# A change to a kernel

A Trainium2 kernel in raw Bass. Each change is traced through the code before it is run; then its result is given, and at the end why.

## The inputs

From the reference program:

~~~python
D_MODEL = 2048
BATCH = 1
SEQ = 256
DEPTH = 2
N_MIXERS = 4
DEEPNORM_ALPHA = (2.0 * DEPTH) ** 0.25
DEEPNORM_BETA = (8.0 * DEPTH) ** -0.25
LN_EPS = 1e-5
D_FF = 4 * D_MODEL
NEG_INF = -1e30
LRU_WIDTH = D_MODEL
LRU_BLOCKS = 8
LRU_BLOCK_W = LRU_WIDTH // LRU_BLOCKS
CONV_WIDTH = 4
LRU_C = 8.0
ATTN_HEAD_DIM = 128
ATTN_HEADS = D_MODEL // ATTN_HEAD_DIM
MOBA_BLOCK = 256
MOBA_TOPK = 3
MOBA_Q_CHUNK = 16
ROPE_THETA = 500000.0
ROPE_DIM = ATTN_HEAD_DIM // 4
RWKV_HEAD_DIM = 64
RWKV_HEADS = D_MODEL // RWKV_HEAD_DIM
RWKV_DECAY_LORA = 96
RWKV_AAA_LORA = 96
RWKV_GATE_LORA = 256
RWKV_LNX_EPS = 64e-5
POOL_WINDOWS = (2, 4, 8, 16)
POOL_GROUPS = len(POOL_WINDOWS)
POOL_GROUP_W = D_MODEL // POOL_GROUPS
kernel_name = "hybrid_rglru_moba_rwkv7_pool_deepnorm"
~~~

The reference program's inputs, by name, type and shape:

~~~text
x: float32 [1, 256, 2048]
ln_g: float32 [2, 2, 2048]
ln_b: float32 [2, 2, 2048]
mlp_w1: float32 [2, 2048, 8192]
mlp_w2: float32 [2, 8192, 2048]
rg_w_in: float32 [1, 2048, 4096]
rg_conv_w: float32 [1, 4, 2048]
rg_conv_b: float32 [1, 2048]
rg_gate_a_w: float32 [1, 8, 256, 256]
rg_gate_a_b: float32 [1, 8, 256]
rg_gate_x_w: float32 [1, 8, 256, 256]
rg_gate_x_b: float32 [1, 8, 256]
rg_lambda: float32 [1, 2048]
rg_w_out: float32 [1, 2048, 2048]
moba_w_qkv: float32 [1, 2048, 6144]
moba_w_out: float32 [1, 2048, 2048]
rwkv_mu: float32 [0, 6, 2048]
rwkv_w_rkv: float32 [0, 3, 2048, 2048]
rwkv_w0: float32 [0, 2048]
rwkv_w_w1: float32 [0, 2048, 96]
rwkv_w_w2: float32 [0, 96, 2048]
rwkv_a0: float32 [0, 2048]
rwkv_a_w1: float32 [0, 2048, 96]
rwkv_a_w2: float32 [0, 96, 2048]
rwkv_g_w1: float32 [0, 2048, 256]
rwkv_g_w2: float32 [0, 256, 2048]
rwkv_k_k: float32 [0, 2048]
rwkv_k_a: float32 [0, 2048]
rwkv_r_k: float32 [0, 32, 64]
rwkv_lnx_g: float32 [0, 2048]
rwkv_lnx_b: float32 [0, 2048]
rwkv_w_out: float32 [0, 2048, 2048]
pool_w: float32 [0, 4, 512, 512]
pool_scale: float32 [0, 2048]
~~~

## The kernel

This version passes the check below. Parts that the changes do not touch are left out, as marked.

~~~python
from contextlib import ExitStack
import numpy as np
import concourse.bass as bass
from concourse import mybir
F32 = mybir.dt.float32
F32R = mybir.dt.float32r
ALU = mybir.AluOpType
ACT = mybir.ActivationFunctionType
AX_X = mybir.AxisListType.X
P = 128
T = 256
D = 2048
NC = D // P
HALVES = T // P
GROUP = 4
NG = NC // GROUP
COLS = GROUP * P
KCH = 2
BLOCKS = NC // KCH
BLK = KCH * COLS
SPLITS = 4
AHEAD = 4
# ... lines 23 to 26 left out
CONV = 4
# ... lines 28 to 36 left out
B_G = B_GATES + BLOCKS
B_RO = B_G + NG * BLOCKS
B_MLP0 = B_RO + NG * BLOCKS
B_QKV = B_MLP0 + 2 * SLABS * NG * BLOCKS
B_MO = B_QKV + 3 * NG * BLOCKS
B_MLP1 = B_MO + NG * BLOCKS
B_END = B_MLP1 + 2 * SLABS * NG * BLOCKS
SLAB_BLOCKS = 2 * NG * BLOCKS
T_U, T_G, T_RO, T_MLP0, T_MO, T_MLP1 = 0, 4, 8, 12, 44, 48
R_X, R_CONV, R_RO, R_LN0, R_SQ0, R_LN1, R_ATT, R_LN2, R_SQ1 = 0, 8, 16, 24, 32, 64, 72, 80, 88
# ... lines 47 to 52 stand in the diff
                rope, out):
    with ExitStack() as ctx:
        def sb(name, shape, dt=F32):
            return ctx.enter_context(nc.sbuf_tensor(name, shape, dt))
        def sem(name):
            return ctx.enter_context(nc.semaphore(name))
        xin = sb("xin", [P, NC, 2, T], F32R)
        hid = sb("hid", [P, NC, 2, T], F32R)
        acc = sb("acc", [P, NC, T])
        f1 = sb("f1", [P, NC * T])
        f2 = sb("f2", [P, NC * T])
        f3 = sb("f3", [P, NC * T])
        e1 = sb("e1", [P, GROUP, T])
        e2 = sb("e2", [P, GROUP, T])
        wst = sb("wst", [P, BLOCKS, BLK])
        wh = sb("wh", [P, SPLITS, BLK], F32R)
        wl = sb("wl", [P, SPLITS, BLK], F32R)
        prm = sb("prm", [P, 256])
        ident = sb("ident", [P, P])
        eps = sb("eps", [P, 1])
        ones = sb("ones", [P, P])
        maskt = sb("maskt", [P, 3 * P])
        ropet = sb("ropet", [32, 2, T])
        small = sb("small", [P, 8, NC])
        stat = sb("stat", [P, 4, 8])
        ps = ctx.enter_context(nc.psum_tensor("ps", [P, 8, 512], F32))
        u3 = f1[:, :].rearrange("p (c t) -> p c t", t=T)
        r3 = f2[:, :].rearrange("p (c t) -> p c t", t=T)
        i3 = f3[:, :].rearrange("p (c t) -> p c t", t=T)
        qg = f1[:, 0:1024].rearrange("p (c t) -> p c t", t=T)
        kg = f1[:, 1024:2048].rearrange("p (c t) -> p c t", t=T)
        vg = f1[:, 2048:3072].rearrange("p (a n) -> p a n", a=HALVES)
        rot = f1[:, 3072:4096].rearrange("p (c t) -> p c t", t=T)
# ... lines 86 to 93 stand in the diff
        prm_loaded = sem("prm_loaded")
        wh_done = sem("wh_done")
        wl_done = sem("wl_done")
        mm_done = sem("mm_done")
        pair_ready = sem("pair_ready")
        psum_free = sem("psum_free")
        xt_done = sem("xt_done")
        xt_hi = sem("xt_hi")
# ... lines 102 to 121 left out
        prod_done = sem("prod_done")
        prod_hi = sem("prod_hi")
        acc_half = sem("acc_half")
        pool_sum = sem("pool_sum")
        acc_ready = sem("acc_ready")
        sq_hl = sem("sq_hl")
        sq_val = sem("sq_val")
        sq_hi = sem("sq_hi")
# ... lines 130 to 149 stand in the diff
        scores_done = sem("scores_done")
        att_link = sem("att_link")
        bias_ready = sem("bias_ready")
        exp_done = sem("exp_done")
        p_ready = sem("p_ready")
        v_stored = sem("v_stored")
        pt_done = sem("pt_done")
        pt_copied = sem("pt_copied")
        pv_done = sem("pv_done")
        pv_hi = sem("pv_hi")
        out_t = sem("out_t")
        out_copied = sem("out_copied")
# ... lines 162 to 169 stand in the diff
            return w.rearrange("(b k p) n -> b p k n", k=KCH, p=P)[:, :, :, bass.ds(first, COLS)]
        block = ctx.enter_context(nc.Block())
        @block.sync
        def _(sp):
            def load_block(src, kb, b):
                if b is not None:
                    sp.wait_ge(wl_done, b - (BLOCKS - 1))
                sp.dma_start(wst[:, kb, :].rearrange("p (k n) -> p k n", k=KCH), src)\
                  .then_inc(stage_full[kb], 16)
            def load_turn(w, col, b):
                col = sp.snap(col)
                src = cols_of(w, col)
                for kb in range(BLOCKS):
                    load_block(src[kb], kb, b + kb)
            w_in = rg_w_in[0]
            first = cols_of(w_in, D)
            x_tok = f1[:, :].rearrange("p (a n) -> p a n", a=HALVES)
            for kb in range(BLOCKS):
                if kb < NG:
                    sp.dma_start(x_tok[:, :, kb * COLS:(kb + 1) * COLS],
                                 x[0].rearrange("(a p) n -> p a n", p=P)[:, :, kb * COLS:(kb + 1) * COLS])\
                      .then_inc(x_loaded[kb], 16)
                load_block(first[kb], kb, None)
            with sp.Fori(1, NG) as t:
                load_turn(w_in, D + t * COLS, B_U + t * BLOCKS)
            for gb in range(BLOCKS):
                w = (rg_gate_a_w, rg_gate_x_w)[(gb // 2) % 2]
                n0 = (gb // 4) * 4 + (gb % 2) * 2
                sp.wait_ge(wl_done, B_GATES + gb - (BLOCKS - 1))
# ... lines 199 to 201 left out
            with sp.Fori(0, NG) as t:
                load_turn(w_in, t * COLS, B_G + t * BLOCKS)
            with sp.Fori(0, NG) as t:
                load_turn(rg_w_out[0], t * COLS, B_RO + t * BLOCKS)
            def load_mlp(layer, b0):
                with sp.Fori(0, SLABS) as s:
# ... lines 208 to 211 left out
                    with sp.Fori(0, NG) as t:
                        b = b0 + NG * BLOCKS + s * SLAB_BLOCKS + t * BLOCKS
                        slab = sp.snap(s + 0)
                        col = sp.snap(t * COLS)
                        for kb in range(BLOCKS):
                            src = w2[bass.ds(slab, 1), kb * KCH * P:(kb + 1) * KCH * P,
# ... lines 218 to 228 left out
            for g in range(NG):
                sp.wait_ge(out_copied, g + 1)
                sp.dma_start(out[0].rearrange("(a p) n -> p a n", p=P)[:, :, g * COLS:(g + 1) * COLS],
                             o3[:, :, g * COLS:(g + 1) * COLS]).then_inc(stored, 16)
            sp.wait_ge(stored, 16 * NG)
        @block.gpsimd
        def _(pool):
            pool.memset(ident[:, :], 0.0).then_inc(consts, 1)
            pool.memset(ones[:, :], 1.0 / D).then_inc(consts, 1)
            pool.memset(maskt[:, :], 0.0).then_inc(consts, 1)
            pool.wait_ge(consts, 3)
            pool.affine_select(out=ident[:, :], in_=ident[:, :], compare_op=ALU.not_equal, fill=1.0,
                               base=0, pattern=[[-1, P]], channel_multiplier=1).then_inc(consts, 1)
            for lo, base, n in ((0, 0, P), (P, P, 2 * P)):
                pool.affine_select(out=maskt[:, lo:lo + n], in_=maskt[:, lo:lo + n],
# ... lines 244 to 246 left out
            for g in range(NG):
                rows = slice(g * GROUP, (g + 1) * GROUP)
                if g >= 1:
                    pool.wait_ge(ui_ready, g)
                pool.tensor_tensor(e1[:, :, :], hid[:, rows, 0, :], hid[:, rows, 1, :], ALU.add)\
                    .then_inc(ui_sum, 1)
                pool.wait_ge(ui_sum, g + 1)
                pool.tensor_tensor(i3[:, rows, :], i3[:, rows, :], e1[:, :, :], ALU.mult)\
                    .then_inc(ui_ready, 1)
            for g in range(NG):
                rows = slice(g * GROUP, (g + 1) * GROUP)
                pool.wait_ge(rec_link, g + 1)
                pool.wait_ge(ui_ready, g + 1)
                pool.tensor_tensor(i3[:, rows, :], i3[:, rows, :], r3[:, rows, :], ALU.mult)\
                    .then_inc(b_ready, 1)
            def residual(use, ready):
                for g in range(NG):
                    rows = slice(g * GROUP, (g + 1) * GROUP)
                    pool.wait_ge(pair_ready, ready + 2 * g + 2)
                    pool.tensor_tensor(acc[:, rows, :], xin[:, rows, 0, :], xin[:, rows, 1, :],
                                       ALU.add).then_inc(pool_sum, 1)
# ... lines 268 to 300 stand in the diff
                    turn(src, j, b + j * BLOCKS, ready)
            def input_group(g):
                pe.wait_ge(x_loaded[g], 16)
                if g >= 2:
                    pe.wait_ge(pair_ready, 2 * (g - 1))
                for k in range(GROUP):
                    for h in range(HALVES):
                        c = g * GROUP + k
                        mm = pe.transpose(xt_bank(g)[:, k, h * P:(h + 1) * P],
                                          f1[:, h * D + c * P:h * D + (c + 1) * P], ident[:, :])
                mm.then_inc(xt_done, 1)
            def parameters():
                pe.wait_ge(prm_loaded, 16 * 8)
                pe.wait_ge(pair_ready, R_X + 6)
                for k in range(2):
                    mm = pe.transpose(ps[:, 4, k * P:(k + 1) * P], f2[:, k * P:(k + 1) * P], ident[:, :])
                mm.then_inc(prm_t, 1)
# ... lines 318 to 320 left out
            turn(xin, 0, B_U, R_X, {2: lambda: input_group(2), 4: lambda: input_group(3), 6: parameters})
            pe.wait_ge(prm_ready, 1)
            turn(xin, 1, B_U + BLOCKS, R_X)
            pair(xin, B_U + 2 * BLOCKS, R_X, T_U + 2)
            for gt in range(4):
                dst = banks(gt % 2)
                if gt < 2:
                    pe.wait_ge(psum_free, T_G + gt - 1)
                else:
                    pe.wait_ge(sig_done, gt - 1)
                pe.wait_ge(pair_ready, R_CONV + 4 * (gt // 2) + 4)
                for half in range(2):
                    gb = 2 * gt + half
                    pe.wait_ge(wl_done, B_GATES + gb + 1)
                    s = gb % SPLITS
                    for nl in range(2):
                        n = (gt // 2) * 4 + half * 2 + nl
                        for vc in range(2):
                            o = half * 4 + nl * 2 + vc
                            o_ap = dst[:, o // 2, (o % 2) * T:(o % 2 + 1) * T]
                            for kk in range(2):
                                w = slice((nl * 2 + kk) * LRU_W + vc * P, (nl * 2 + kk) * LRU_W + (vc + 1) * P)
                                c = 2 * n + kk
                                pe.matmul(o_ap, wh[:, s, w], hid[:, c, 0, :], start=(kk == 0), stop=False)
                                pe.matmul(o_ap, wh[:, s, w], hid[:, c, 1, :], start=False, stop=False)
                                mm = pe.matmul(o_ap, wl[:, s, w], hid[:, c, 0, :], start=False,
                                               stop=(kk == 1))
                    mm.then_inc(mm_done, 1)
            pe.wait_ge(sig_done, 3)
            with pe.Fori(0, NG // 2) as h:
                for j in range(2):
                    if j == 1:
                        pe.wait_ge(sig_done, 4)
                    pe.wait_ge(psum_free, h * 2 + (T_G + j - 1))
                    turn(xin, j, B_G + h * (2 * BLOCKS) + j * BLOCKS, R_X)
            def last_pair(src, b, ready, free, n):
                def shift():
# ... lines 358 to 376 stand in the diff
            def mlp(b0, ready_x, ready_h, free, n):
                def w1(s, slabs_blocks, slabs_turns):
                    with pe.Fori(0, NG // 2) as h:
                        pair(xin, b0 + slabs_blocks + h * (2 * BLOCKS), ready_x, free + slabs_turns + h * 2)
                with pe.Fori(0, SLABS - 1) as s:
                    w1(s, s * SLAB_BLOCKS, s * (2 * NG))
                    with pe.Fori(0, NG // 2) as h:
                        pair(hid, b0 + NG * BLOCKS + s * SLAB_BLOCKS + h * (2 * BLOCKS),
                             ready_h + s * (2 * NG), free + NG + s * (2 * NG) + h * 2)
# ... lines 386 to 388 left out
                free_out = free + NG + s * 2 * NG
                pair(hid, out, ready_h + s * (2 * NG), free_out)
                last_pair(hid, out + 2 * BLOCKS, ready_h + s * (2 * NG), free_out + 2, n)
            out_unit(B_RO, R_RO, T_RO, 0)
            mlp(B_MLP0, R_LN0, R_SQ0, T_MLP0, 1)
            with pe.Fori(0, NG // 2) as it:
                for j in range(2):
                    g = it * 2 + j
                    X, Y = banks(j), banks(1 - j)
                    b = B_QKV + it * (6 * BLOCKS) + j * (3 * BLOCKS)
                    turn(xin, j, b, R_LN1)
                    pe.wait_ge(pair_ready, it * 4 + (2 * j + R_ATT))
                    turn(xin, 1 - j, b + BLOCKS, R_LN1)
                    pe.wait_ge(qk_ready, it * 4 + 2 * j + 1)
                    for kb in range(BLOCKS):
                        if kb == BLOCKS // 2:
                            pe.wait_ge(qk_ready, it * 4 + 2 * j + 2)
                            for h in range(GROUP):
                                pe.matmul(Y[:, h, 0:P], qg[:, h, 0:P], kg[:, h, 0:P], start=True, stop=True)
                                mm = pe.matmul(Y[:, h, P:3 * P], qg[:, h, P:T], kg[:, h, :],
                                               start=True, stop=True)
                            mm.then_inc(scores_done, 1)
                        pe.wait_ge(wl_done, b + 2 * BLOCKS + kb + 1)
                        s = kb % SPLITS
                        for kk in range(KCH):
                            c = kb * KCH + kk
                            w = slice(kk * COLS, (kk + 1) * COLS)
                            for a in range(HALVES):
                                tok = slice(a * P, (a + 1) * P)
                                pe.matmul(X[:, a, :], xin[:, c, 0, tok], wh[:, s, w], start=(c == 0), stop=False)
                                pe.matmul(X[:, a, :], xin[:, c, 1, tok], wh[:, s, w], start=False, stop=False)
                                mm = pe.matmul(X[:, a, :], xin[:, c, 0, tok], wl[:, s, w], start=False,
                                               stop=(c == NC - 1))
                        mm.then_inc(mm_done, 1)
                    pe.wait_ge(p_ready, g + 1)
                    for h in range(GROUP):
                        for k in range(3):
                            mm = pe.transpose(Y[:, h, k * P:(k + 1) * P], prob[:, h, k * P:(k + 1) * P],
                                              ident[:, :])
                        mm.then_inc(pt_done, 1)
                    pe.wait_ge(v_stored, g + 1)
                    for h in range(GROUP):
                        pe.wait_ge(pt_copied, it * (2 * GROUP) + j * GROUP + h + 1)
                        o_ap = X[:, 2 + h // 2, (h % 2) * T:(h % 2 + 1) * T]
                        pe.matmul(o_ap, vg[:, 0, h * P:(h + 1) * P], probt[:, h, 0:2 * P],
                                  start=True, stop=False)
                        mm = pe.matmul(o_ap[:, P:T], vg[:, 1, h * P:(h + 1) * P], probt[:, h, 2 * P:3 * P],
                                       start=False, stop=True)
                    mm.then_inc(pv_done, 1)
            out_unit(B_MO, R_ATT, T_MO, 2)
# ... lines 439 to 452 stand in the diff
            for dst, n, src in ((f2[0:64, 0:P], 64, ln_g), (f2[64:128, 0:P], 64, ln_b)):
                act.dma_start(dst, src.rearrange("a b (c p) -> (a b c) p", p=P)).then_inc(prm_loaded, 16)
            act.dma_start(f2[0:64, P:2 * P], rg_conv_w.rearrange("l k (c p) -> (l k c) p", p=P))\
               .then_inc(prm_loaded, 16)
            act.dma_start(f2[64:80, P:2 * P], rg_conv_b.rearrange("l (c p) -> (l c) p", p=P))\
               .then_inc(prm_loaded, 16)
            act.dma_start(f2[80:96, P:2 * P], rg_gate_a_b.rearrange("l n (c p) -> (l n c) p", p=P))\
# ... lines 460 to 465 left out
            def split_hi(b, turn_no, off):
                kb = off % BLOCKS
                act.wait_ge(stage_full[kb], turn_no * 16 + 16 * (off // BLOCKS + 1))
                if not (isinstance(b, int) and b + off < SPLITS):
                    act.wait_ge(mm_done, b + (off - (SPLITS - 1)))
                act.activation(wh[:, off % SPLITS, :], wst[:, kb, :], ACT.Copy).then_inc(wh_done, 1)
            def splits(b, turn_no, lo=AHEAD, hi=AHEAD + BLOCKS):
                for off in range(lo, hi):
                    split_hi(b, turn_no, off)
            def take_hl(half, b, dst, done):
                act.wait_ge(mm_done, b + BLOCKS)
                act.activation(dst, banks(half)[:, :, T:2 * T], ACT.Copy).then_inc(done, 1)
            act.wait_ge(consts, 3)
            act.activation(eps[:, :], ones[:, 0:1], ACT.Copy, scale=LN_EPS * D).then_inc(eps_ready, 1)
            for g in range(NG):
                act.wait_ge(xt_done, g + 1)
                act.activation(xin[:, g * GROUP:(g + 1) * GROUP, 0, :], xt_bank(g), ACT.Copy).then_inc(xt_hi, 1)
                splits(0, 0, *FIRST[g])
            def conv_hi_part(g):
                act.wait_ge(conv_link, (g + 1) * CONV)
                act.activation(hid[:, g * GROUP:(g + 1) * GROUP, 0, :], e1[:, :, :], ACT.Copy)\
                   .then_inc(conv_hi, 1)
            for t in range(NG):
                b = B_U + t * BLOCKS
                splits(b, t, AHEAD, AHEAD + CONV)
                if t == 1:
                    act.wait_ge(sp_abs, 1)
                    act.activation(small[:, 1, :], small[:, 0, :], ACT.Exp, scale=-1.0).then_inc(sp_exp, 1)
# ... lines 494 to 498 left out
            for gt in range(4):
                splits(B_GATES, B_GATES // BLOCKS, AHEAD + 2 * gt, AHEAD + 2 * gt + 2)
                act.wait_ge(mm_done, B_GATES + 2 * gt + 2)
                dst, bias = ((r3, C_BA), (i3, C_BX))[gt % 2]
# ... lines 503 to 521 left out
            def gelu(g):
                act.wait_ge(psum_free, T_G + g + 1)
                act.activation(acc[:, g * GROUP:(g + 1) * GROUP, :], acc[:, g * GROUP:(g + 1) * GROUP, :],
                               ACT.Gelu_apprx_tanh).then_inc(gelu_done, 1)
            def product_hi(g):
                act.wait_ge(prod_done, g + 1)
                act.activation(hid[:, g * GROUP:(g + 1) * GROUP, 0, :], acc[:, g * GROUP:(g + 1) * GROUP, :],
                               ACT.Copy).then_inc(prod_hi, 1)
# ... lines 530 to 532 left out
            for t in range(NG):
                b, no = B_G + t * BLOCKS, B_G // BLOCKS + t
                off = AHEAD
                for k, (what, g) in enumerate(work[t]):
                    if t < 2 or k % 2 == 0:
                        splits(b, no, off, off + 2)
                        off += 2
                    what(g)
                splits(b, no, off, LATE)
                take_hl(t % 2, b, acc[:, t * GROUP:(t + 1) * GROUP, :], hl_copied)
                splits(b, no, LATE)
            gelu(NG - 1)
            product_hi(NG - 1)
            def last_pair(b, no, free, n, end=False):
                def square(g):
                    act.activation(squares[:, g * GROUP:(g + 1) * GROUP, :],
                                   acc[:, g * GROUP:(g + 1) * GROUP, :], ACT.Square).then_inc(ln_squared, 1)
                splits(b, no, AHEAD, BLOCKS)
                for g in range(2):
                    act.wait_ge(ln_centred, 2 * n + g + 1)
                    square(g)
                splits(b, no, BLOCKS)
                b, no = b + BLOCKS, no + 1
# ... lines 556 to 591 stand in the diff
            def copy_out(g):
                act.wait_ge(out_t, 2 * g + 2)
                act.activation(f2[:, :].rearrange("p (a n) -> p a n", a=HALVES)[:, :, g * COLS:(g + 1) * COLS],
                               banks(0)[:, 2 * (g % 2):2 * (g % 2) + 2, :], ACT.Copy).then_inc(out_copied, 1)
            def out_unit(b0, free, n):
                for j in range(2):
                    splits(b0 + j * BLOCKS, b0 // BLOCKS + j)
                last_pair(b0 + 2 * BLOCKS, b0 // BLOCKS + 2, free + 2, n)
            def mlp(b0, sq, free, n, end=False):
                def w1_turns(s, h):
                    for j in range(2):
                        b = b0 + s * SLAB_BLOCKS + h * (2 * BLOCKS) + j * BLOCKS
                        m = sq + s * NG + h * 2 + j
                        no = b0 // BLOCKS + s * (2 * NG) + h * 2 + j
                        splits(b, no, AHEAD, LATE)
                        take_hl(j, b, e1[:, :, :], sq_hl)
                        splits(b, no, LATE)
                        act.wait_ge(sq_val, m + 1)
                        rows = bass.ds(h * (2 * GROUP) + j * GROUP, GROUP)
                        act.activation(hid[:, rows, 0, :], e2[:, :, :], ACT.Copy).then_inc(sq_hi, 1)
# ... lines 612 to 625 left out
                last_pair(out, out // BLOCKS, free + s * 2 * NG + NG + 2, n, end)
            out_unit(B_RO, T_RO, 0)
            mlp(B_MLP0, 0, T_MLP0, 1)
            with act.Fori(0, NG // 2) as it:
                for j in range(2):
                    g = it * 2 + j
                    b = B_QKV + it * (6 * BLOCKS) + j * (3 * BLOCKS)
                    no = B_QKV // BLOCKS + it * 6 + j * 3
# ... lines 634 to 640 left out
                    for h in range(GROUP):
                        for a, cols in enumerate((slice(0, P), slice(P, 3 * P))):
                            ex = act.activation(prob[:, h, cols], prob[:, h, cols], ACT.Exp, scale=QK_SCALE,
                                                bias=stat[:, h, 2 + a:3 + a], accum_out=stat[:, h, 4 + a:5 + a])
                    ex.then_inc(exp_done, 1)
                    splits(bv, nv, AHEAD + 4, LATE)
                    act.wait_ge(mm_done, bv + BLOCKS)
                    act.activation(vg, banks(j)[:, 0:2, :], ACT.Copy).then_inc(v_stored, 1)
# ... lines 649 to 653 left out
                    act.activation(hid[:, bass.ds(g * GROUP, GROUP), 0, :],
                                   banks(j)[:, 2:4, :].rearrange("p b (c t) -> p (b c) t", t=T),
                                   ACT.Copy).then_inc(pv_hi, 1)
# ... lines 657 to 660 left out
        def _(dve):
            def split_lo(b, off):
                dve.wait_ge(wh_done, b + (off + 1))
                if not (isinstance(b, int) and b + off < SPLITS):
                    dve.wait_ge(mm_done, b + (off - (SPLITS - 1)))
                dve.tensor_tensor(wl[:, off % SPLITS, :], wst[:, off % BLOCKS, :], wh[:, off % SPLITS, :],
                                  ALU.subtract).then_inc(wl_done, 1)
            def splits(b, lo=AHEAD, hi=AHEAD + BLOCKS):
                for off in range(lo, hi):
                    split_lo(b, off)
# ... lines 671 to 673 left out
            for g in range(NG):
                dve.wait_ge(xt_hi, g + 1)
                dve.tensor_tensor(xin[:, g * GROUP:(g + 1) * GROUP, 1, :], xt_bank(g),
                                  xin[:, g * GROUP:(g + 1) * GROUP, 0, :], ALU.subtract)\
                   .then_inc(pair_ready, 2)
                splits(0, *FIRST[g])
            links = [0]
            def link(ins):
                links[0] += 1
                ins.then_inc(sp_link, 1)
# ... lines 684 to 686 left out
            def softplus_abs():
                dve.wait_ge(prm_t, 1)
                dve.tensor_copy(prm[:, :], ps[:, 4, 0:256]).then_inc(prm_ready, 1)
# ... lines 690 to 699 left out
            def softplus_series():
# ... lines 701 to 707 left out
                dve.tensor_scalar(pos4, p, LRU_C / 2, None, ALU.mult).then_inc(sp_ready, 1)
            def conv_step(g, k):
                if k == 0:
                    dve.wait_ge(psum_free, T_U + g + 1)
                    if g >= 1:
                        dve.wait_ge(pair_ready, R_CONV + 2 * g)
                for q in range(GROUP):
                    c = g * GROUP + q
                    col = C_CONVW + (CONV - 1 - k) * NC + c
                    if k == 0:
                        ins = dve.tensor_scalar(e1[:, q, :], u3[:, c, :], prm[:, col:col + 1],
                                                prm[:, C_CONVB + c:C_CONVB + c + 1], ALU.mult, ALU.add)
                    else:
                        ins = dve.scalar_tensor_tensor(out=e1[:, q, k:T], in0=u3[:, c, 0:T - k],
                                                       scalar=prm[:, col:col + 1], in1=e1[:, q, k:T],
                                                       op0=ALU.mult, op1=ALU.add)
                ins.then_inc(conv_link, 1)
            def conv_lo(g):
                rows = slice(g * GROUP, (g + 1) * GROUP)
                dve.wait_ge(conv_hi, g + 1)
                dve.tensor_tensor(hid[:, rows, 1, :], e1[:, :, :], hid[:, rows, 0, :], ALU.subtract)\
                   .then_inc(pair_ready, 2)
            for t in range(NG):
# ... lines 731 to 742 left out
                add_hh(t % 2, u3[:, t * GROUP:(t + 1) * GROUP, :], hl_copied, t + 1).then_inc(psum_free, 1)
# ... lines 744 to 752 left out
            def root(g):
                rows = slice(g * GROUP, (g + 1) * GROUP)
                dve.wait_ge(rec_root, g + 1)
                dve.scalar_tensor_tensor(out=r3[:, rows, :], in0=u3[:, rows, :], scalar=1.0,
                                         in1=r3[:, rows, :], op0=ALU.add, op1=ALU.mult).then_inc(rec_link, 1)
            def states(g):
                dve.wait_ge(b_ready, g + 1)
                for c in range(g * GROUP, (g + 1) * GROUP):
                    ins = dve.tensor_tensor_scan(out=r3[:, c, :], data0=u3[:, c, :], data1=i3[:, c, :],
                                                 initial=0.0, op0=ALU.mult, op1=ALU.add)
                ins.then_inc(h_ready, 1)
            def product(g):
                rows = slice(g * GROUP, (g + 1) * GROUP)
# ... lines 766 to 769 left out
            def product_lo(g):
                rows = slice(g * GROUP, (g + 1) * GROUP)
                dve.wait_ge(prod_hi, g + 1)
                dve.tensor_tensor(hid[:, rows, 1, :], acc[:, rows, :], hid[:, rows, 0, :], ALU.subtract)\
                   .then_inc(pair_ready, 2)
# ... lines 775 to 777 left out
            for t in range(NG):
# ... lines 779 to 792 left out
                add_hh(t % 2, acc[:, t * GROUP:(t + 1) * GROUP, :], hl_copied, T_G + t + 1)\
                    .then_inc(psum_free, 1)
# ... lines 795 to 797 left out
            def add_turn(half, b, rows, n):
                dve.wait_ge(mm_done, b + BLOCKS)
                dve.tensor_tensor(acc[:, rows, :], acc[:, rows, :], banks(half)[:, :, 0:T], ALU.add)\
                   .then_inc(acc_half, 1)
                dve.wait_ge(acc_half, n + 1)
                dve.tensor_tensor(acc[:, rows, :], acc[:, rows, :], banks(half)[:, :, T:2 * T], ALU.add)\
                   .then_inc(psum_free, 1)
            def last_pair(b, use, n0, free, n, end=False):
                rows = [slice(g * GROUP, (g + 1) * GROUP) for g in range(NG)]
                dve.wait_ge(psum_free, free)
                dve.wait_ge(acc_ready, NG * use + NG)
                dve.tensor_reduce(ln_sum, acc[:, 0:2 * GROUP, :].rearrange("p c t -> p t c"), AX_X, ALU.add)\
                   .then_inc(ln_part, 1)
                splits(b, AHEAD, AHEAD + 3)
                dve.wait_ge(ln_mm, 3 * n + 1)
                dve.tensor_scalar(ln_shift, ps[:, 4, 0:T], float(NC) / (2 * GROUP), None, ALU.mult)\
                   .then_inc(ln_shifted, 1)
                dve.wait_ge(ln_shifted, n + 1)
                for g in range(NG):
                    if g == 2:
                        splits(b, AHEAD + 3, AHEAD + 4)
                    dve.tensor_tensor(acc[:, rows[g], :], acc[:, rows[g], :],
                                      ln_shift.unsqueeze(1).to_broadcast([P, GROUP, T]), ALU.subtract)\
                       .then_inc(ln_centred if g < 2 else ln_late, 1)
                splits(b, AHEAD + 4, LATE)
                dve.wait_ge(ln_late, 2 * n + 2)
                add_turn(0, b, rows[2], n0)
                splits(b, LATE)
                b += BLOCKS
                dve.wait_ge(psum_free, free + 1)
                dve.tensor_reduce(ln_sum, acc[:, 0:3 * GROUP, :].rearrange("p c t -> p t c"), AX_X, ALU.add)\
                   .then_inc(ln_sums, 1)
                splits(b, AHEAD, AHEAD + 3)
# ... lines 831 to 893 stand in the diff
                for t in range(2):
                    b = b0 + t * BLOCKS
                    splits(b, AHEAD, LATE)
                    dve.wait_ge(acc_ready, NG * use + t + 1)
                    add_turn(t, b, slice(t * GROUP, (t + 1) * GROUP), n0 + t)
                    splits(b, LATE)
                last_pair(b0 + 2 * BLOCKS, use, n0 + 2, free + 2, n)
            def mlp(b0, sq, use, n0, free, n, end=False):
                def w1_turns(s, h):
                    for j in range(2):
                        b = b0 + s * SLAB_BLOCKS + h * (2 * BLOCKS) + j * BLOCKS
                        m = sq + s * NG + h * 2 + j
                        rows = bass.ds(h * (2 * GROUP) + j * GROUP, GROUP)
                        splits(b, AHEAD, LATE)
                        add_hh(j, e1[:, :, :], sq_hl, m + 1).then_inc(psum_free, 1)
                        dve.wait_ge(psum_free, free + s * (2 * NG) + h * 2 + (j + 1))
                        dve.scalar_tensor_tensor(out=e2[:, :, :], in0=e1[:, :, :], scalar=0.0, in1=e1[:, :, :],
                                                 op0=ALU.max, op1=ALU.mult).then_inc(sq_val, 1)
                        splits(b, LATE)
                        dve.wait_ge(sq_hi, m + 1)
                        dve.tensor_tensor(hid[:, rows, 1, :], e2[:, :, :], hid[:, rows, 0, :], ALU.subtract)\
                           .then_inc(pair_ready, 2)
                def w2_turns(s, h):
                    for j in range(2):
                        b = b0 + NG * BLOCKS + s * SLAB_BLOCKS + h * (2 * BLOCKS) + j * BLOCKS
                        splits(b, AHEAD, LATE)
# ... lines 920 to 922 left out
                        splits(b, LATE)
# ... lines 924 to 940 left out
            with dve.Fori(0, NG // 2) as it:
                for j in range(2):
                    g = it * 2 + j
                    b = B_QKV + it * (6 * BLOCKS) + j * (3 * BLOCKS)
                    for part, dst in enumerate((qg, kg)):
# ... lines 946 to 948 left out
                        add_hh((j, 1 - j)[part], dst, hl_copied, T_RO + n + 1).then_inc(qk_link, 1)
                        dve.wait_ge(qk_link, links + 1)
                        dve.tensor_tensor(cosd[0:32, :, :], dst[0:32, :, :], cos_t, ALU.mult)
                        dve.stream_shuffle(rot[0:32, :, :], dst[0:32, :, :], swap).then_inc(qk_link, 1)
# ... lines 953 to 984 left out
                    rows = bass.ds(g * GROUP, GROUP)
                    dve.tensor_tensor(hid[:, rows, 1, :],
                                      banks(j)[:, 2:4, :].rearrange("p b (c t) -> p (b c) t", t=T),
                                      hid[:, rows, 0, :], ALU.subtract).then_inc(pair_ready, 2)
# ... lines 989 to 1014 left out
~~~

## The check

Each version is built for the chip and then run in the instruction-level simulator with its race detector on. The run must end, and the outputs must be finite and agree with the reference within bounds. A version can fail by a data race, a semaphore race, a deadlock, NaN or inf, wrong values, a read of memory that it has not written, or a refusal by the build. The simulator fills memory that was never written with NaN and refuses most reads of bytes that still belong to an earlier tile. The race detector takes semaphore waits and drains, with what follows from them, as order. Queue order serves between TensorE's matmuls and transposes, except in the row-tile case below; on another engine it does not order a compute instruction's write after an earlier compute instruction's read, whatever the distance. It also counts as data races, when nothing orders them, two engines on one PSUM bank and 32-partition quadrant, reads included; two matmuls from different row tiles of one tiling mode into one bank and quadrant; and two Pool instructions in which different Q7 cores both read or both write the same 16 partitions, the cores being counted from each operand's start partition. A wait on an engine's compute instruction covers its earlier compute instructions. Most reads of SBUF or PSUM bytes last written under another tensor's name are refused, padding included.

## Change 1, to the kernel above

~~~diff
--- before.py
+++ after.py
@@ -47,6 +47,8 @@
 LATE = AHEAD + BLOCKS - 1
 FIRST = ((0, 1), (1, 2), (2, 4), (4, 4))
 STEPS = NC // 2
+DVE_STEPS = 4
+PIECES = ((0, 2), (2, 3), (3, 4))
 C_LNG, C_LNB, C_CONVW, C_CONVB, C_BA, C_BX, C_LAM = 0, 64, 128, 192, 208, 224, 240
 def build_trunk(nc, x, ln_g, ln_b, mlp_w1, mlp_w2, rg_w_in, rg_conv_w, rg_conv_b, rg_gate_a_w,
                 rg_gate_a_b, rg_gate_x_w, rg_gate_x_b, rg_lambda, rg_w_out, moba_w_qkv, moba_w_out,
@@ -86,8 +88,8 @@
         cosd = f2[:, 3072:4096].rearrange("p (c t) -> p c t", t=T)
         prob = f2[:, 0:1536].rearrange("p (h n) -> p h n", n=3 * P)
         probt = f2[:, 1536:3072].rearrange("p (h n) -> p h n", n=3 * P)
-        (ln_shift, ln_sum, ln_sumsq, ln_sum3, ln_sumsq3, ln_sqm, ln_var_t, ln_std, ln_rstd) = \
-            (f3[:, k * T:(k + 1) * T] for k in range(9))
+        (ln_shift, ln_sum, ln_sumsq, ln_pair, ln_pairsq, ln_mean, ln_sqm, ln_var_t, ln_std, ln_rstd) = \
+            (f3[:, k * T:(k + 1) * T] for k in range(10))
         squares = f1[:, :].rearrange("p (c t) -> p c t", t=T)
         stage_full = [sem(f"stage_full{s}") for s in range(BLOCKS)]
         x_loaded = [sem(f"x_loaded{g}") for g in range(NG)]
@@ -130,20 +132,22 @@
         ln_part = sem("ln_part")
         ln_mm = sem("ln_mm")
         ln_shifted = sem("ln_shifted")
+        ln_centred = sem("ln_centred")
         ln_late = sem("ln_late")
-        ln_zero = sem("ln_zero")
-        ln_centred = sem("ln_centred")
         ln_squared = sem("ln_squared")
         ln_sums = sem("ln_sums")
+        piece_mm = sem("piece_mm")
+        piece_half = sem("piece_half")
+        piece_added = sem("piece_added")
+        ln_pairs = sem("ln_pairs")
         ln_sqmean = sem("ln_sqmean")
-        ln_inv = sem("ln_inv")
+        ln_copied = sem("ln_copied")
         ln_var = sem("ln_var")
         ln_root = sem("ln_root")
+        ln_inv = sem("ln_inv")
+        ln_zero = sem("ln_zero")
+        ln_zero_p = sem("ln_zero_p")
         ln_scaled = sem("ln_scaled")
-        ln_value = sem("ln_value")
-        ln_first = sem("ln_first")
-        half_added = sem("half_added")
-        half_done = sem("half_done")
         ln_hi = sem("ln_hi")
         qk_link = sem("qk_link")
         qk_ready = sem("qk_ready")
@@ -162,8 +166,6 @@
         stored = sem("stored")
         def banks(half):
             return ps[:, 4 * half:4 * half + 4, :]
-        def step_of(k):
-            return (e1, e2)[k // 2 % 2][:, 2 * (k % 2):2 * (k % 2) + 2, :]
         def xt_bank(g):
             return ps[:, 4 + 2 * (g % 2):6 + 2 * (g % 2), :].rearrange("p b (c t) -> p (b c) t", t=T)
         def cols_of(w, first):
@@ -268,33 +270,57 @@
                     pool.wait_ge(pool_sum, use * NG + g + 1)
                     pool.tensor_scalar(acc[:, rows, :], acc[:, rows, :], ALPHA, None, ALU.mult)\
                         .then_inc(acc_ready, 1)
+            def norm(n):
+                pool.wait_ge(piece_added, 2 * n + 1)
+                pool.tensor_tensor(ln_pair, acc[:, 12, :], acc[:, 13, :], ALU.add).then_inc(ln_pairs, 1)
+                pool.wait_ge(ln_squared, 6 * n + 4)
+                pool.tensor_tensor(ln_pairsq, squares[:, 12, :], squares[:, 13, :], ALU.add)\
+                    .then_inc(ln_pairs, 1)
+                pool.wait_ge(ln_copied, n + 1)
+                for k in range(DVE_STEPS, STEPS):
+                    at = slice(2 * k, 2 * k + 2)
+                    pool.tensor_tensor(acc[:, at, :], acc[:, at, :],
+                                       ln_mean.unsqueeze(1).to_broadcast([P, 2, T]), ALU.subtract)\
+                        .then_inc(ln_zero_p, 1)
             residual(0, R_RO)
+            norm(0)
             residual(1, R_LN0)
+            norm(1)
             residual(2, R_LN1)
+            norm(2)
             residual(3, R_LN2)
+            norm(3)
         @block.tensor
         def _(pe):
             def turn(src, half, b, ready, between={}, last=False):
                 dst = banks(half)
-                for kb in range(BLOCKS):
+                def tile(c, n):
+                    s = c // KCH % SPLITS
+                    w = slice(c % KCH * COLS + n * P, c % KCH * COLS + (n + 1) * P)
+                    pe.matmul(dst[:, n, :], wh[:, s, w], src[:, c, :, :], start=(c == 0), stop=False)
+                    return pe.matmul(dst[:, n, 0:T], wl[:, s, w], src[:, c, 0, :],
+                                     start=False, stop=(c == NC - 1))
+                whole = BLOCKS - 2 if last else BLOCKS
+                for kb in range(whole):
                     if kb in between:
                         between[kb]()
                     pe.wait_ge(pair_ready, ready + (kb + 1))
                     pe.wait_ge(wl_done, b + kb + 1)
-                    s = kb % SPLITS
-                    tiles = [(kk, n) for kk in range(KCH) for n in range(GROUP)]
-                    if last and kb == BLOCKS - 1:
-                        tiles = [(kk, n) for n in range(GROUP) for kk in range(KCH)]
-                    for kk, n in tiles:
-                        c = kb * KCH + kk
-                        w = slice(kk * COLS + n * P, kk * COLS + (n + 1) * P)
-                        pe.matmul(dst[:, n, :], wh[:, s, w], src[:, c, :, :],
-                                  start=(c == 0), stop=False)
-                        mm = pe.matmul(dst[:, n, 0:T], wl[:, s, w], src[:, c, 0, :],
-                                       start=False, stop=(c == NC - 1))
-                        if last and kb == BLOCKS - 1 and (kk, n) == (1, 1):
-                            mm.then_inc(half_done, 1)
+                    for c in range(kb * KCH, (kb + 1) * KCH):
+                        for n in range(GROUP):
+                            mm = tile(c, n)
                     mm.then_inc(mm_done, 1)
+                if last:
+                    between[whole]()
+                    pe.wait_ge(pair_ready, ready + BLOCKS)
+                    pe.wait_ge(wl_done, b + BLOCKS)
+                    for k, (first, end) in enumerate(PIECES):
+                        for n in range(first, end):
+                            for c in range(whole * KCH, NC):
+                                mm = tile(c, n)
+                        if k < 2:
+                            mm.then_inc(piece_mm, 1)
+                    mm.then_inc(mm_done, 2)
             def pair(src, b, ready, free):
                 for j in range(2):
                     pe.wait_ge(psum_free, free + (j - 1))
@@ -358,19 +384,29 @@
                     pe.wait_ge(psum_free, free)
                     pe.wait_ge(ln_part, n + 1)
                     pe.matmul(ps[:, 4, 0:T], ones[:, :], ln_sum, start=True, stop=True).then_inc(ln_mm, 1)
+                def mean_of(k, what, first=False, end=False):
+                    return pe.matmul(ps[:, k, 0:T], ones[:, :], what, start=first, stop=end)
+                def totals():
+                    pe.wait_ge(psum_free, free + 1)
+                    for k, total in enumerate((ln_sum, ln_sumsq)):
+                        pe.wait_ge(ln_sums, 2 * n + k + 1)
+                        mean_of(k, total, first=True)
                 pe.wait_ge(psum_free, free - 1)
                 turn(src, 0, b, ready, {BLOCKS // 2: shift})
                 pe.wait_ge(psum_free, free)
                 pe.wait_ge(ln_shifted, n + 1)
-                turn(src, 1, b + BLOCKS, ready, last=True)
+                turn(src, 1, b + BLOCKS, ready, {BLOCKS - 2: totals}, last=True)
+                for k, what in enumerate((ln_pair, ln_pairsq)):
+                    pe.wait_ge(ln_pairs, 2 * n + k + 1)
+                    mean_of(k, what)
+                pe.wait_ge(piece_added, 2 * n + 2)
+                mean_of(0, acc[:, 14, :])
+                pe.wait_ge(ln_squared, 6 * n + 5)
+                mean_of(1, squares[:, 14, :])
                 pe.wait_ge(psum_free, free + 2)
-                for k, total in enumerate((ln_sum, ln_sumsq)):
-                    pe.wait_ge(ln_sums, 4 * n + k + 1)
-                    pe.matmul(ps[:, 4 + k, 0:T], ones[:, :], total, start=True, stop=False)
-                for k, total in enumerate((ln_sum3, ln_sumsq3)):
-                    pe.wait_ge(ln_sums, 4 * n + k + 3)
-                    pe.matmul(ps[:, 4 + k, 0:T], ones[:, :], total, start=False, stop=True)\
-                      .then_inc(ln_mm, 1)
+                mean_of(0, acc[:, 15, :], end=True).then_inc(ln_mm, 1)
+                pe.wait_ge(ln_squared, 6 * n + 6)
+                mean_of(1, squares[:, 15, :], end=True).then_inc(ln_mm, 1)
             def out_unit(b, ready, free, n):
                 pair(hid, b, ready, free)
                 last_pair(hid, b + 2 * BLOCKS, ready, free + 2, n)
@@ -439,14 +475,16 @@
             mlp(B_MLP1, R_LN2, R_SQ1, T_MLP1, 3)
             for k in range(STEPS):
                 g = k // 2
-                pe.wait_ge(ln_value, 3 * (STEPS - 1) + k + 1)
+                pe.wait_ge(ln_hi, 3 * NC + 2 * k + 2)
+                if k == 0:
+                    pe.wait_ge(ln_sqmean, 4)
                 if k % 2 == 0 and g >= 2:
                     pe.wait_ge(out_copied, g - 1)
                 for a in range(HALVES):
                     for q in range(2):
                         to = (k % 2) * 2 + q
                         mm = pe.transpose(banks(0)[:, 2 * (g % 2) + a, to * P:(to + 1) * P],
-                                          step_of(k)[:, q, a * P:(a + 1) * P], ident[:, :])
+                                          acc[:, 2 * k + q, a * P:(a + 1) * P], ident[:, :])
                 mm.then_inc(out_t, 1)
         @block.scalar
         def _(act):
@@ -556,36 +594,28 @@
                 splits(b, no, AHEAD, AHEAD + 2)
                 act.wait_ge(psum_free, free + 1)
                 square(2)
-                splits(b, no, AHEAD + 2, BLOCKS if end else LATE)
-                act.wait_ge(psum_free, free + 2)
-                square(3)
+                splits(b, no, AHEAD + 2, BLOCKS if end else BLOCKS + 2)
+                for k, (first, last) in enumerate(PIECES):
+                    if k < 2:
+                        act.wait_ge(piece_added, 2 * n + k + 1)
+                    else:
+                        act.wait_ge(psum_free, free + 2)
+                    at = slice((NG - 1) * GROUP + first, (NG - 1) * GROUP + last)
+                    act.activation(squares[:, at, :], acc[:, at, :], ACT.Square).then_inc(ln_squared, 1)
                 act.wait_ge(ln_mm, 3 * n + 2)
-                act.activation(ln_sqm, ps[:, 4, 0:T], ACT.Square).then_inc(ln_sqmean, 1)
+                act.activation(ln_mean, ps[:, 0, 0:T], ACT.Copy).then_inc(ln_copied, 1)
+                act.activation(ln_sqm, ps[:, 0, 0:T], ACT.Square).then_inc(ln_sqmean, 1)
                 act.wait_ge(ln_var, n + 1)
                 act.activation(ln_std, ln_var_t, ACT.Sqrt, bias=eps[:, 0:1]).then_inc(ln_root, 1)
                 if not end:
-                    act.wait_ge(ln_first, n + 1)
-                    act.activation(xin[:, 0:2, 0, :], step_of(0), ACT.Copy).then_inc(ln_hi, 1)
-                for k in range(0 if end else 1, STEPS):
-                    act.wait_ge(ln_scaled, n * STEPS + k + 1)
-                    if k >= 4:
-                        if end:
-                            act.wait_ge(out_t, k - 3)
-                        else:
-                            act.wait_ge(pair_ready, (R_LN0, R_LN1, R_LN2)[n] + k - 3)
-                    for q in range(2):
-                        c = n * NC + 2 * k + q
-                        v = act.activation(step_of(k)[:, q, :], acc[:, 2 * k + q, :], ACT.Identity,
-                                           scale=prm[:, C_LNG + c:C_LNG + c + 1],
-                                           bias=prm[:, C_LNB + c:C_LNB + c + 1])
-                    v.then_inc(ln_value, 1)
-                    if end:
-                        if k % 2 and k > 1:
-                            copy_out(k // 2 - 1)
-                        continue
-                    act.wait_ge(ln_value, n * (STEPS - 1) + k)
-                    act.activation(xin[:, 2 * k:2 * k + 2, 0, :], step_of(k), ACT.Copy).then_inc(ln_hi, 1)
-                    if k == 2:
+                    splits(b, no, BLOCKS + 2, LATE)
+                for c in range(NC):
+                    act.wait_ge(ln_scaled, n * NC + c + 1)
+                    act.activation(acc[:, c, :] if end else xin[:, c, 0, :], acc[:, c, :], ACT.Identity,
+                                   bias=prm[:, C_LNB + n * NC + c:C_LNB + n * NC + c + 1]).then_inc(ln_hi, 1)
+                    if end and c % GROUP == 1 and c > GROUP:
+                        copy_out(c // GROUP - 1)
+                    if not end and c == 3:
                         splits(b, no, LATE)
                 if end:
                     copy_out(NG - 1)
@@ -831,63 +861,59 @@
                 dve.wait_ge(ln_squared, NG * n + 3)
                 dve.tensor_reduce(ln_sumsq, squares[:, 0:3 * GROUP, :].rearrange("p c t -> p t c"),
                                   AX_X, ALU.add).then_inc(ln_sums, 1)
-                splits(b, AHEAD + 3, BLOCKS if end else LATE)
-                for k in range(2):
-                    dve.wait_ge(half_done if k == 0 else mm_done, n + 1 if k == 0 else b + BLOCKS)
-                    pair = slice(rows[3].start + 2 * k, rows[3].start + 2 * k + 2)
-                    for col in range(2):
-                        add = dve.tensor_tensor(acc[:, pair, :], acc[:, pair, :],
-                                                banks(1)[:, 2 * k:2 * k + 2, col * T:(col + 1) * T], ALU.add)
-                        if col == 0:
-                            add.then_inc(half_added, 1)
-                            dve.wait_ge(half_added, 2 * n + k + 1)
-                add.then_inc(psum_free, 1)
-                dve.wait_ge(psum_free, free + 2)
-                dve.tensor_reduce(ln_sum3, acc[:, rows[3], :].rearrange("p c t -> p t c"), AX_X, ALU.add)\
-                   .then_inc(ln_sums, 1)
-                dve.wait_ge(ln_squared, NG * n + 4)
-                dve.tensor_reduce(ln_sumsq3, squares[:, rows[3], :].rearrange("p c t -> p t c"),
-                                  AX_X, ALU.add).then_inc(ln_sums, 1)
+                splits(b, AHEAD + 3, BLOCKS if end else BLOCKS + 2)
+                for k, (first, last) in enumerate(PIECES):
+                    if k < 2:
+                        dve.wait_ge(piece_mm, 2 * n + k + 1)
+                    else:
+                        dve.wait_ge(mm_done, b + BLOCKS)
+                    piece = slice(rows[3].start + first, rows[3].start + last)
+                    dve.tensor_tensor(acc[:, piece, :], acc[:, piece, :], banks(1)[:, first:last, 0:T], ALU.add)\
+                       .then_inc(piece_half, 1)
+                    dve.wait_ge(piece_half, 3 * n + k + 1)
+                    dve.tensor_tensor(acc[:, piece, :], acc[:, piece, :],
+                                      banks(1)[:, first:last, T:2 * T], ALU.add)\
+                       .then_inc(piece_added if k < 2 else psum_free, 1)
                 def centre(k):
                     at = slice(2 * k, 2 * k + 2)
                     dve.tensor_tensor(acc[:, at, :], acc[:, at, :],
-                                      ps[:, 4, 0:T].unsqueeze(1).to_broadcast([P, 2, T]), ALU.subtract)\
+                                      ln_mean.unsqueeze(1).to_broadcast([P, 2, T]), ALU.subtract)\
                        .then_inc(ln_zero, 1)
                 def scale(k):
-                    at = slice(2 * k, 2 * k + 2)
-                    dve.wait_ge(ln_zero, STEPS * n + k + 1)
-                    dve.tensor_tensor(acc[:, at, :], acc[:, at, :],
-                                      ln_rstd.unsqueeze(1).to_broadcast([P, 2, T]), ALU.mult)\
-                       .then_inc(ln_scaled, 1)
+                    if k < DVE_STEPS:
+                        dve.wait_ge(ln_zero, DVE_STEPS * n + k + 1)
+                    else:
+                        dve.wait_ge(ln_zero_p, (STEPS - DVE_STEPS) * n + k - DVE_STEPS + 1)
+                    for c in (2 * k, 2 * k + 1):
+                        col = C_LNG + n * NC + c
+                        dve.scalar_tensor_tensor(out=acc[:, c, :], in0=acc[:, c, :], scalar=prm[:, col:col + 1],
+                                                 in1=ln_rstd, op0=ALU.mult, op1=ALU.mult).then_inc(ln_scaled, 1)
                 def lo(k):
-                    dve.wait_ge(ln_hi, n * STEPS + k + 1)
-                    dve.tensor_tensor(xin[:, 2 * k:2 * k + 2, 1, :], step_of(k), xin[:, 2 * k:2 * k + 2, 0, :],
-                                      ALU.subtract).then_inc(pair_ready, 1)
+                    for c in (2 * k, 2 * k + 1):
+                        dve.wait_ge(ln_hi, n * NC + c + 1)
+                        col = C_LNB + n * NC + c
+                        ins = dve.scalar_tensor_tensor(out=xin[:, c, 1, :], in0=acc[:, c, :],
+                                                       scalar=prm[:, col:col + 1], in1=xin[:, c, 0, :],
+                                                       op0=ALU.add, op1=ALU.subtract)
+                    ins.then_inc(pair_ready, 1)
+                dve.wait_ge(psum_free, free + 2)
+                dve.wait_ge(ln_copied, n + 1)
+                centre(0)
                 dve.wait_ge(ln_sqmean, n + 1)
                 dve.wait_ge(ln_mm, 3 * n + 3)
-                dve.tensor_tensor(ln_var_t, ps[:, 5, 0:T], ln_sqm, ALU.subtract).then_inc(ln_var, 1)
-                centre(0)
+                dve.tensor_tensor(ln_var_t, ps[:, 1, 0:T], ln_sqm, ALU.subtract).then_inc(ln_var, 1)
+                centre(1)
                 dve.wait_ge(ln_root, n + 1)
                 dve.reciprocal(ln_rstd, ln_std).then_inc(ln_inv, 1)
                 dve.wait_ge(ln_inv, n + 1)
-                scale(0)
-                if not end:
-                    dve.wait_ge(ln_scaled, STEPS * n + 1)
-                    for q in range(2):
-                        col = n * NC + q
-                        v = dve.tensor_scalar(step_of(0)[:, q, :], acc[:, q, :],
-                                              prm[:, C_LNG + col:C_LNG + col + 1],
-                                              prm[:, C_LNB + col:C_LNB + col + 1], ALU.mult, ALU.add)
-                    v.then_inc(ln_first, 1)
-                for k in range(1, STEPS):
-                    centre(k)
-                    if not end and k == 1:
-                        lo(0)
+                for k in range(STEPS):
                     scale(k)
-                    if not end and k >= 2:
-                        lo(k - 1)
-                    if not end and k == 3:
-                        splits(b, LATE)
+                    if not end and k != 1:
+                        lo(k - 1 if k else 0)
+                    if 1 <= k < DVE_STEPS - 1:
+                        centre(k + 1)
+                    if not end and k in (1, 2):
+                        splits(b, BLOCKS + 1 + k, BLOCKS + 2 + k)
                 if not end:
                     lo(STEPS - 1)
             def out_unit(b0, use, n0, free, n):
~~~

### Trace

**Step 1. Hunks in order.**
- Constants: `DVE_STEPS = 4`, `PIECES`.
- f3 views: `ln_pair`, `ln_pairsq`, `ln_mean` are new; ten slices, 2560 of 4096 columns.
- Semaphores: new `piece_mm`, `piece_half`, `piece_added`, `ln_pairs`, `ln_copied`, `ln_zero_p`; four removed.
- `step_of` removed.
- Pool: `norm(n)` adds chunks 12 and 13, and centres chunks 8 to 15.
- PE `turn`: the last turn does blocks 6 and 7 by pieces; `piece_mm` +1 twice, `mm_done` +2 once.
- PE `last_pair`: statistics move from banks 4, 5 to banks 0, 1.
- PE output: transposes read `acc`; waits on `ln_hi`, `ln_sqmean`.
- ACT `last_pair`: three piece squares, `ln_mean` copy, per-chunk Identity.
- DVE `last_pair`: piece adds, new `centre`, `scale`, `lo`.

**Step 2. Count of `ln_squared`.** ACT increments it in `square(0)`, `square(1)`, `square(2)`, then once for each of three pieces: 6 per layer norm, formerly 4. Pool and PE use `6 * n + 4`, `+ 5`, `+ 6`, which match pieces 0, 1, 2.
The DVE context line is unchanged: `dve.wait_ge(ln_squared, NG * n + 3)`, with NG = 16 // 4 = 4. It guards `tensor_reduce(ln_sumsq, squares[:, 0:3 * GROUP, :] ...)`.
- n=0: waits 3, met by `square(2)`. Correct.
- n=1: waits 7. The count stands at 6 after n=0, so 7 is `square(0)` of n=1. `square(2)` gives 9.
- n=2: waits 11; the count is already 12 before any square of n=2. Needed: 15.
- n=3: waits 15; already 18. Needed: 21.

**Step 3. Does another wait order `square(2)` before that reduce?** At n=1, in the last turn (base b), ACT runs `splits(b, no, AHEAD, AHEAD + 2)` (offsets 4, 5), `wait_ge(psum_free, free + 1)`, `square(2)`, then offsets 6 onward.
DVE runs `wait_ge(psum_free, free + 1)`, the `ln_sum` reduce, `splits(b, AHEAD, AHEAD + 3)` (offsets 4, 5, 6), then the wait and the `ln_sumsq` reduce.
`split_lo(b, 6)` has `dve.wait_ge(wh_done, b + (off + 1))` = b+7. That value comes from ACT's `split_hi` at offset 6, the first instruction of `splits(b, no, AHEAD + 2, ...)`, which stands after `square(2)`. The check states that a wait on an engine's compute instruction covers its earlier compute instructions. So `wh_done >= b+7` covers `square(0..2)` of the same n. The stale count is too weak, yet the data race is closed by `wh_done`. `wh_done` is absolute: every offset is split once per turn, so b+7 names that instruction.

**Step 4. Is the stale wait a semaphore race?** All increments of `ln_squared` come from ACT in one order, so value 7, 11 or 15 is reached by one definite instruction. No clear occurs. Nothing ambiguous here.

**Step 5. `mm_done` +2 in the last turn.** Blocks 0 to 5 give b+1..b+6; the final matmul jumps to b+8. Who waits for b+7? `split_hi` and `split_lo` wait `b + off - 3`: offset 10 waits b+7 and offset 11 waits b+8. Offset 10 writes slot 2, used by block 6, which all three pieces read; b+7 is met only by the jump, after piece 2. One increment meets it. ACT stops at `BLOCKS + 2` (offsets to 9, `mm_done` b+6) before the piece squares, DVE likewise, so neither blocks before the pieces. PE needs `wl_done >= b+8`, offset 7, done earlier.

**Step 6. Splits and deadlock.** ACT: offset 10 after the Sqrt (`BLOCKS + 2` to LATE = 11), offset 11 after c == 3. DVE: k=1 gives offset 10, k=2 gives offset 11. DVE offset 11 waits for ACT offset 11, which needs `ln_scaled` n·16+4, given by `scale(1)`, earlier. `lo` order: k=0 lo(0), k=1 none, k=2 lo(1), …, k=7 lo(6), then lo(7): eight `pair_ready` increments in order. `centre`: 0, 1, then 2 at k=1, 3 at k=2; `scale(2)` and `scale(3)` come later. `ln_zero` 4 per n, `ln_zero_p` 4 per n, `ln_pairs` 2 per n, `ln_sums` 2 per n, `ln_mm` 3 per n, `ln_hi` 16 per n also at end; `3*16 + 2k + 2` peaks at 64. Pool `norm(n)` precedes `residual(n+1)`, which waits for `pair_ready` from `lo`; no cycle.

**Step 7. Banks 0 and 1.** `totals` waits `psum_free >= free + 1`, DVE's `add_turn(0, ...)` having read banks 0 to 3. The groups in banks 0 and 1 start there; pieces write banks 4 to 7 only, so the written-bits survive. ACT reads bank 0 after `ln_mm` 3n+2, the last write to it; PE then writes only bank 1. DVE reads bank 1 after 3n+3. Does the next turn overwrite bank 0 while ACT reads? It waits `pair_ready` ready+1, from lo(0), after `ln_root`, after both ACT reads and after the `ln_var` read. At the end, k=0 waits `ln_hi` 50, downstream of the same chain. Piece adds: DVE reads banks 4, 5 after `piece_mm` 2n+1 while PE writes bank 6; distinct banks.

**Step 8. Writes to `acc` against readers.** Pool centres chunks 8 to 15 after `ln_copied` n+1. That Copy follows ACT's squares, so they are covered; it waits `ln_mm` 3n+2, covering PE's reads of chunks 14, 15, and through `psum_free` free+2 all DVE adds and reduces. Pool's own read of chunks 12, 13 for `ln_pair` is covered: PE waited `ln_pairs` before that `ln_mm`. DVE `centre(0)` has the same waits; `centre(1..3)` stand behind them. At end, ACT writes `acc[:, c]` in place after `ln_scaled`.

**Step 9. Pool against Pool.** All operands span 128 partitions from 0, so each core keeps its 16 partitions. `residual(n+1)` writes group g after `pair_ready` ready+2g+2, covering lo, ACT's Identity and the centring through `ln_zero_p`. `ln_pair` is rewritten at n+1 after `piece_added`, long after PE's read. `ln_mean` rewrite follows `scale(7)` of the former n by chain.

**Step 10. `xin` writes.** ACT writes `xin[:, c, 0]` after `ln_scaled`, downstream of all PE matmuls and of `acc_ready`. `lo` reads it after `ln_hi`. Output of Identity and of `scalar_tensor_tensor` into float32r: ACT Copy and `tensor_tensor` already write this dtype; whether the builder treats these opcodes alike lies outside the printed lines, and the Trainium skill does not say.

**Step 11. Values.** Mean: chunks 0–11, pair 12+13, 14, 15, each times 1/D; squares likewise. `scale` gives (x−mean)·g·rstd; hi = round(that + b); lo = (that + b) − hi. `scalar_tensor_tensor` inputs start at partition 0. `copy_out` at c = 5, 9, 13 waits `out_t` 2, 4, 6, needing `ln_hi` up to chunks 3, 7, 11: already issued.

**Step 12. Weighing.** The only mismatch is the stale `NG * n + 3`, and it is masked. The riskiest access is the `ln_sumsq` read of `squares[:, 8:12]`, closed by `dve.wait_ge(wh_done, b + (off + 1))` at offset 6. Remaining risk lies in the +2 increment and left-out lines. The forecast is a pass.

Verdict before the run: it passes the check (chance of passing: 72 in 100).

### Result

The version passed the check.

## Why change 1 passed

A near version failed with a data race:

~~~text
PsumBankConflict: PSUM bank conflict (core 0): Activation READ(ps) and the earlier DVE READ(ps) both use PSUM bank 0, partitions 0-31, and nothing orders them: the earlier instruction is DVE instruction #255 and engine Activation is only synchronized with DVE instructions through #254.
Prior Instruction I-10505 : DVE TensorTensor wait:S[ln_mm]>=2 out=[dt.float32@acc_set:[[4096, 128], [1, 512]]] in=[dt.float32@acc_set:[[4096, 128], [1, 512]], dt.float32@ps_set:[[4096, 128], [0, 2], [1, 256]]] op=AluOpType.subtract  update:S[ln_zero]++1
[cut]
~~~

From that version to this one (the hunks that bear on the fault; 2 others are left out):

~~~diff
--- before.py
+++ after.py
@@ -604,6 +604,6 @@
                     act.activation(squares[:, at, :], acc[:, at, :], ACT.Square).then_inc(ln_squared, 1)
                 act.wait_ge(ln_mm, 3 * n + 2)
+                act.activation(ln_mean, ps[:, 0, 0:T], ACT.Copy).then_inc(ln_copied, 1)
                 act.activation(ln_sqm, ps[:, 0, 0:T], ACT.Square).then_inc(ln_sqmean, 1)
-                act.activation(ln_mean, ps[:, 0, 0:T], ACT.Copy).then_inc(ln_copied, 1)
                 act.wait_ge(ln_var, n + 1)
                 act.activation(ln_std, ln_var_t, ACT.Sqrt, bias=eps[:, 0:1]).then_inc(ln_root, 1)
@@ -875,8 +875,8 @@
                                       banks(1)[:, first:last, T:2 * T], ALU.add)\
                        .then_inc(piece_added if k < 2 else psum_free, 1)
-                def centre(k, mean):
+                def centre(k):
                     at = slice(2 * k, 2 * k + 2)
                     dve.tensor_tensor(acc[:, at, :], acc[:, at, :],
-                                      mean.unsqueeze(1).to_broadcast([P, 2, T]), ALU.subtract)\
+                                      ln_mean.unsqueeze(1).to_broadcast([P, 2, T]), ALU.subtract)\
                        .then_inc(ln_zero, 1)
                 def scale(k):
@@ -898,11 +898,10 @@
                     ins.then_inc(pair_ready, 1)
                 dve.wait_ge(psum_free, free + 2)
-                dve.wait_ge(ln_mm, 3 * n + 2)
-                centre(0, ps[:, 0, 0:T])
+                dve.wait_ge(ln_copied, n + 1)
+                centre(0)
                 dve.wait_ge(ln_sqmean, n + 1)
                 dve.wait_ge(ln_mm, 3 * n + 3)
                 dve.tensor_tensor(ln_var_t, ps[:, 1, 0:T], ln_sqm, ALU.subtract).then_inc(ln_var, 1)
-                dve.wait_ge(ln_copied, n + 1)
-                centre(1, ln_mean)
+                centre(1)
                 dve.wait_ge(ln_root, n + 1)
                 dve.reciprocal(ln_rstd, ln_std).then_inc(ln_inv, 1)
~~~

The change moves the layer-norm mean into PSUM bank 0, and both ScalarE and VectorE need it. It holds because, once the mean is complete, only ScalarE reads that bank. After `act.wait_ge(ln_mm, 3 * n + 2)`, ScalarE copies `ps[:, 0, 0:T]` to `ln_mean` in SBUF and squares it. VectorE runs `dve.wait_ge(ln_copied, n + 1)` and then `centre(0)`, which reads `ln_mean`. Its `ln_var_t` line reads bank 1.

The near version ran `centre(0, ps[:, 0, 0:T])` behind `ln_mm` `3 * n + 2`, the same value that releases ScalarE. The message's I-10505 is that subtract at n = 0: `ln_mm >= 2`, a broadcast PSUM input, and an update of `ln_zero`. The ScalarE reader is not named; it is likely the Square into `ln_sqm`.

The rule comes from the check and the message: two engines on one bank and quadrant need an ordering wait, reads included. The Trainium skill, "PSUM — Partial Sum Buffer", reports that a ScalarE read against a VectorE read raises a collision error on trn2 and corrupts reads. The earlier kernel's `centre` also read PSUM, but behind `dve.wait_ge(ln_sqmean, n + 1)`.

The passing version keeps the stale `NG * n + 3` on `ln_squared`: at n = 1 it waits for 7 where 9 is needed. `wh_done >= b + 7` at offset 6 covers `square(2)`. Chip behaviour: not run.

The trace in hindsight. Steps 3 and 7 decided it. Step 3 closed the stale `ln_squared` wait (7, 11, 15 against the needed 9, 15, 21) through `wh_done >= b + 7`. Step 7 placed ScalarE on bank 0 and VectorE on bank 1, though it did not name `centre` reading `ln_mean` instead of PSUM as the line that keeps them apart.

The result settles, for the build and simulator only, the `mm_done` +2 jump of step 5 and the float32r outputs left open in step 10. Step 3's claim that every offset is split once per turn rested partly on left-out lines; step 10 rested on unprinted builder behaviour.

To carry over. When a change moves a matmul statistic to another PSUM bank or alters the waits before its readers, list every engine that reads that bank and find a wait between each pair, read against read included. When the increments per pass of a semaphore change, recount the unchanged waits on it and name the wait that covers each stale one.
